# A change to a kernel

A Trainium2 kernel in raw Bass. Each change is traced through the code before it is run; then its result is given, and at the end why.

## The inputs

From the reference program:

~~~python
D_MODEL = 1024
BATCH = 1
SEQ = 512
DEPTH = 2
CHUNK = 64
N_A_LAYERS = DEPTH // 2
N_B_LAYERS = DEPTH - N_A_LAYERS
EPS = 1e-6
SGU_BLOCK = 128
SGU_WIDTH = 2 * D_MODEL
SGU_GROUPS = 8
SGU_GROUP_DIM = SGU_WIDTH // SGU_GROUPS
N_HEADS = 16
HEAD_DIM = D_MODEL // N_HEADS
Q_BLOCK = 128
N_GROUPS = 4
EXPERTS_PER_GROUP = 8
N_EXPERTS = N_GROUPS * EXPERTS_PER_GROUP
TOP_K = 2
D_EXPERT = D_MODEL // 2
EXPERT_BLOCK = 128
kernel_name = "yoco_gmlp_fox_hmoe_trunk"
_drawn_inputs = setup_inputs
def setup_inputs(seed: int = 0) -> dict:
    key = jax.random.key(seed)
    ks = jax.random.split(key, 32)
    def nrm(k, shape, scale):
        return jax.random.normal(k, shape, jnp.float32) * scale
    def gain(k, shape):
        return 1.0 + 0.02 * jax.random.normal(k, shape, jnp.float32)
    NA, NB, L = N_A_LAYERS, N_B_LAYERS, DEPTH
    return {
        "x": nrm(ks[0], (BATCH, SEQ, D_MODEL), 1.0),
        "a_norm": gain(ks[1], (NA, D_MODEL)),
        "a_w_in": nrm(ks[2], (NA, D_MODEL, 2 * SGU_WIDTH), D_MODEL ** -0.5),
        "a_b_in": nrm(ks[3], (NA, 2 * SGU_WIDTH), 0.01),
        "a_v_norm": gain(ks[4], (NA, SGU_WIDTH)),
        "a_w_s": nrm(ks[5], (NA, SGU_GROUPS, SGU_BLOCK, SGU_BLOCK), SGU_BLOCK ** -0.5),
        "a_b_s": gain(ks[6], (NA, SGU_GROUPS, SGU_BLOCK)),
        "a_w_out": nrm(ks[7], (NA, SGU_WIDTH, D_MODEL), SGU_WIDTH ** -0.5),
        "kv_norm": gain(ks[8], (D_MODEL,)),
        "kv_w": nrm(ks[9], (D_MODEL, 2 * D_MODEL + N_HEADS), D_MODEL ** -0.5),
        "kv_b_f": nrm(ks[10], (N_HEADS,), 0.01),
        "k_norm": gain(ks[11], (HEAD_DIM,)),
        "b_norm": gain(ks[12], (NB, D_MODEL)),
        "b_w_qg": nrm(ks[13], (NB, D_MODEL, 2 * D_MODEL), D_MODEL ** -0.5),
        "q_norm": gain(ks[14], (NB, HEAD_DIM)),
        "b_w_out": nrm(ks[15], (NB, D_MODEL, D_MODEL), D_MODEL ** -0.5),
        "m_norm": gain(ks[16], (L, D_MODEL)),
        "m_w_group": nrm(ks[17], (L, D_MODEL, N_GROUPS), D_MODEL ** -0.5),
        "m_b_group": nrm(ks[18], (L, N_GROUPS), 0.01),
        "m_w_expert": nrm(ks[19], (L, D_MODEL, N_EXPERTS), D_MODEL ** -0.5),
        "m_b_expert": nrm(ks[20], (L, N_EXPERTS), 0.01),
        "m_w1": nrm(ks[21], (L, N_EXPERTS, D_MODEL, D_EXPERT), D_MODEL ** -0.5),
        "m_w3": nrm(ks[22], (L, N_EXPERTS, D_MODEL, D_EXPERT), D_MODEL ** -0.5),
        "m_w2": nrm(ks[23], (L, N_EXPERTS, D_EXPERT, D_MODEL), D_EXPERT ** -0.5),
    }
def setup_inputs(seed=0):
    import zlib
    import numpy as np
    out = dict(_drawn_inputs(seed))
    spreads = {}
    factors = {'a_b_in': 2.969,
     'kv_norm': 3.213,
     'kv_b_f': 8.0,
     'k_norm': 8.0,
     'b_norm': 4.08,
     'q_norm': 5.244,
     'm_b_group': 3.181,
     'm_b_expert': 3.165}
    for name, (base, spread) in spreads.items():
        noise = np.random.default_rng([zlib.crc32(name.encode()), seed]).standard_normal(out[name].shape)
        drawn = base * np.exp(spread * noise) if base else spread * noise
        out[name] = __import__('jax').numpy.asarray(drawn.astype(out[name].dtype))
    for name, factor in factors.items():
        out[name] = (out[name] * factor).astype(out[name].dtype)
    return out
~~~

## The kernel

This version passes the check below. Parts that the changes do not touch are left out, as marked.

~~~python
from contextlib import ExitStack
import concourse.bass as bass
from concourse import mybir
F32 = mybir.dt.float32
I32 = mybir.dt.int32
BF16 = mybir.dt.bfloat16
F32R = mybir.dt.float32r
ALU = mybir.AluOpType
ACT = mybir.ActivationFunctionType
AX = mybir.AxisListType.X
P = 128
D = 1024
T = 512
NT = T // P
KD = D // P
EPS = 1e-6
# ... lines 17 to 19 left out
HEADS = 16
PAIRS = HEADS // 2
DH = D // HEADS
NG = 4
EPG = 8
NE = NG * EPG
# ... lines 26 to 28 left out
CAP = 32
CG = P // CAP
CW = D // CG
EXTRA = T // CAP - 1
SLOTS = 2 * T
MAX_ITEMS = SLOTS // CAP + NE
N_BASE = MAX_ITEMS + 4
NBUF = 3
COL = 512
# ... lines 38 to 41 left out
def trunk(nc, x_in, a_norm, a_w_in, a_b_in, a_v_norm, a_w_s, a_b_s, a_w_out, kv_norm, kv_w, kv_b_f, k_norm,
          b_norm, b_w_qg, q_norm, b_w_out, m_norm, m_w_group, m_b_group, m_w_expert, m_b_expert,
          m_w1, m_w3, m_w2, out):
    with ExitStack() as ctx:
        def sb(name, shape, dt=F32):
            return ctx.enter_context(nc.sbuf_tensor(name, shape, dt))
        def sem(name):
            return ctx.enter_context(nc.semaphore(name))
# ... lines 50 to 56 left out
        X = sb("X", [P, NT, D])
# ... lines 58 to 60 left out
        gain = sb("gain", [P, D])
        h_tok = H[:, :].rearrange("p (t g k r) -> p t g k r", t=NT, g=CG, k=KD)
        hT = H[:, :].rearrange("p (k n) -> p k n", k=KD)
        TILE = KD * COL
# ... lines 65 to 68 left out
        ring = [EB[1][:, s * TILE:(s + 1) * TILE].rearrange("p (k n) -> p k n", k=KD) for s in range(2)]
        ring_lo = [EB_r[1][:, s * TILE:(s + 1) * TILE].rearrange("p (k n) -> p k n", k=KD) for s in range(2)]
        ring_hi = [EB_r[0][:, s * TILE:(s + 1) * TILE].rearrange("p (k n) -> p k n", k=KD) for s in range(2)]
# ... lines 72 to 83 left out
        V = EB[2][:, 2 * TILE:3 * TILE].rearrange("p (t n) -> p t n", t=NT)
# ... lines 85 to 90 left out
        hrow = [scr(s * D, (s + 1) * D).rearrange("p (k q) -> p k q", k=KD) for s in range(2)]
# ... lines 92 to 102 left out
        xT = scr(CW, 2 * CW).rearrange("p (k c) -> p k c", k=KD)
# ... lines 104 to 107 left out
        S = scr(6 * CW - P, 6 * CW).rearrange("p (c j) -> p c j", c=NT)
        slot_w = scr(6 * CW, 6 * CW + MAX_ITEMS)
# ... lines 110 to 113 left out
        y_parts = SCR_r[:, Y0:Y0 + 4 * CW].rearrange("p (i k n) -> p i k n", i=2, k=2)
# ... lines 115 to 125 left out
        both = route(2 * NT * NE).rearrange("p (k t n) -> p k t n", k=2, t=NT)
# ... lines 127 to 142 left out
        pos_i = sb("pos_i", [P, 8], I32)
        slot_p = sb("slot_p", [P, 1])
        item_slot = sb("item_slot", [P, N_BASE])
        n0_i = sb("n0_i", [1, NE + 2], I32)
        ss = sb("ss", [P, NT])
        rms = sb("rms", [P, NT])
        rinv = sb("rinv", [P, NT])
        vss = sb("vss", [P, NT, 4])
        hss = sb("hss", [P, 2, 8])
        hr = sb("hr", [P, 2, 8])
        nmx = sb("nmx", [P, 3, 2])
        rsum = sb("rsum", [P, 3, 2])
        rrec = sb("rrec", [P, 3, 2])
        eps = sb("eps", [P, 1])
        cols_raw = sb("cols_raw", [N_COLS, P])
        cols = sb("cols", [P, N_COLS])
# ... lines 159 to 164 stand in the diff
        wr = sb("wr", [P, KD, NR])
        br = sb("br", [P, NR])
        ident = sb("ident", [P, P])
        tri = sb("tri", [P, P])
        tri_cap = sb("tri_cap", [NE, NE])
        tri_in = sb("tri_in", [P, P])
        ones = sb("ones", [P, P])
        ident_b = sb("ident_b", [P, P], BF16)
        mask_b = sb("mask_b", [P, P], BF16)
        iota_m = sb("iota_m", [P, NE])
        iota_c = sb("iota_c", [P, CAP])
        thr = sb("thr", [P, EXTRA + 1])
        ps_four = [ctx.enter_context(nc.psum_tensor(f"ps{i}", [P, 4 * COL], F32)) for i in range(2)]
        ps = [ps_four[i // 4][:, i % 4 * COL:(i % 4 + 1) * COL] for i in range(8)]
# ... lines 179 to 186 left out
        w_hi = sem("w_hi")
        w_lo = sem("w_lo")
        h_lo = sem("h_lo")
        acc_ready = sem("acc_ready")
        dve_step = sem("dve_step")
        act_step = sem("act_step")
        norm = {}
        for n in ("a", "kv", "b"):
# ... lines 195 to 200 stand in the diff
        a_diag = sem("a_diag")
        a_bc_done = sem("a_bc_done")
        u_scaled = sem("u_scaled")
        router_scaled = sem("router_scaled")
        router_ht_v = sem("router_ht_v")
# ... lines 206 to 219 left out
        x_moe = sem("x_moe")
# ... lines 221 to 227 left out
        end_moved = sem("end_moved")
# ... lines 229 to 231 left out
        for l in range(2):
# ... lines 233 to 236 left out
            moe[l]["w13"] = sems(f"moe{l}_w13_", NBUF)
            moe[l]["w2"] = sems(f"moe{l}_w2_", NBUF)
        v_out = sem("v_out")
# ... lines 240 to 248 left out
        f_ready = sem("f_ready")
# ... lines 250 to 277 left out
        T_V, T_U, T_O, T_K, T_VV, T_Q, T_G, T_WO = 0, 4, 8, 12, 14, 16, 18, 20
        G_V, G_U, G_K, G_VV, G_Q, G_WO = 0, 16, 32, 40, 48, 56
        def split_no(i):
            return i if i < T_G else i - (T_WO - T_G)
# ... lines 282 to 289 left out
        def slot(e):
            return (e + 1) % NBUF
        block = ctx.enter_context(nc.Block())
        @block.sync
        def _(sp):
            def load_tile(i):
# ... lines 296 to 304 left out
                sp.dma_start(ring[i % 2], tiles[i]).then_inc(tile_loaded[i % 2], 16)
# ... lines 306 to 337 left out
            for t in range(NT):
                sp.dma_start(X[:, t, :], x_in[0, t * P:(t + 1) * P, :]).then_inc(x_loaded[t], 16)
# ... lines 340 to 351 left out
            for i in range(T_K, T_K + 2):
                sp.dma_start(ring[i % 2], tiles[i]).then_inc(tile_loaded[i % 2], 16)
# ... lines 354 to 363 left out
            for t in range(NT):
                sp.wait_ge(x_moe, NT + t + 1)
                sp.dma_start(out[0, t * P:(t + 1) * P, :], X[:, t, :]).then_inc(stored, 16)
            sp.wait_ge(stored, 16 * NT)
        @block.gpsimd
        def _(pool):
# ... lines 370 to 397 left out
            g.affine_select(out=tri_cap[:, :], in_=tri_cap[:, :], compare_op=ALU.is_ge, fill=0.0, base=-1,
                            pattern=[[1, NE]], channel_multiplier=-1).then_inc(const_ready, 1)
# ... lines 400 to 403 left out
            def load_gain(n, src):
                pool.dma_start(gain[:, :], src.partition_broadcast(P)).then_inc(norm[n]["gain"], 16)
# ... lines 406 to 418 left out
            def item_tables(l):
# ... lines 420 to 423 left out
                for k in range(2):
                    g.memset(y_parts[:, :, k, :].bitcast(F32), 0.0).then_inc(m["y_lo" if k else "y_hi"], 1)
# ... lines 426 to 443 left out
            pool.dma_start(wf[:, :, :], kv_w.rearrange("(k p) n -> p k n", p=P)[:, :, 2 * D:2 * D + HEADS])\
                .then_inc(col_loaded, 16)
            pool.dma_start(bf_bc[:, :], kv_b_f.partition_broadcast(P)).then_inc(col_loaded, 16)
            for i in range(2, 4):
                pool.wait_ge(z_ready, 4 * (i - 1) + 1)
                pool.dma_start(b_v[i % 2], a_b_in[0, WIDTH + COL * i:WIDTH + COL * (i + 1)].partition_broadcast(P))\
                    .then_inc(bv_loaded[i % 2], 16)
            load_router(0)
            pool.wait_ge(norm["a"]["hrow"], NT)
            load_gain("kv", kv_norm)
            pool.wait_ge(wst_ready, 2)
            scale_router(0)
            item_tables(0)
# ... lines 457 to 462 stand in the diff
        @block.scalar
        def _(act):
            a = nc.scalar
            done = [0]
            def then(ins):
                done[0] += 1
                ins.then_inc(act_step, 1)
                act.wait_ge(act_step, done[0])
            def block_stats(n, t, ready):
                act.wait_ge(*ready(t))
                then(a.activation(junk, X[:, t, :], ACT.Square, accum_out=ss[:, t:t + 1]))
                a.activation(rms[:, t:t + 1], ss[:, t:t + 1], ACT.Sqrt, bias=eps[:, :], scale=1.0 / D)\
                    .then_inc(norm[n]["rms"], 1)
            def row_sums(n, ready):
                for t in range(NT):
                    block_stats(n, t, ready)
            def turned_hi(n, t):
                for h in range(2):
                    act.wait_ge(norm[n]["tr"], 2 * t + h + 1)
                    a.activation(hT_hi[:, 4 * h:4 * h + 4, t * P:(t + 1) * P],
                                 turn_bank(n, t, h)[:, :].rearrange("p (k n) -> p k n", k=4), ACT.Copy)\
                        .then_inc(norm[n]["ht"], 1)
# ... lines 485 to 487 left out
            def split_hi(j, loads, q0=0, q1=4):
                act.wait_ge(tile_loaded[j], 16 * loads)
                for q in range(q0, q1):
                    a.activation(ring_hi[j][:, 2 * q:2 * q + 2, :], ring[j][:, 2 * q:2 * q + 2, :], ACT.Copy)\
                        .then_inc(w_hi, 1)
            def split_tile(i, q0=0, q1=4):
                split_hi(i % 2, i // 2 + 1, q0, q1)
            def moe_act(l, ready):
                m = moe[l]
                for t in range(NT):
                    act.wait_ge(*ready(t))
                    done[0] += 1
                    a.activation(router_junk, X[:, t, :], ACT.Square, accum_out=ss[:, t:t + 1]).then_inc(act_step, 1)
                    if t >= 2:
                        act.wait_ge(m["logits"], t - 1)
                    act.wait_ge(norm[f"m{l}"]["tr"], 2 * t + 2)
                    a.activation(hTc[t % 2][:, 4:8, :], ps[3][:, :].rearrange("p (k n) -> p k n", k=4), ACT.Copy)\
                        .then_inc(norm[f"m{l}"]["ht"], 1)
                    act.wait_ge(act_step, done[0])
                    a.activation(rms[:, t:t + 1], ss[:, t:t + 1], ACT.Sqrt, bias=eps[:, :], scale=1.0 / D)\
                        .then_inc(norm[f"m{l}"]["rms"], 1)
                    act.wait_ge(router_rinv, NT * l + t + 1)
                    a.activation(h_tok[:, t], X[:, t, :].rearrange("p (g r k) -> p g k r", g=CG, k=KD), ACT.Copy,
                                 scale=rinv[:, t:t + 1]).then_inc(router_rows, 1)
# ... lines 512 to 516 left out
                total = act.value_load(n0_i[0:1, NE:NE + 1], min_val=1, max_val=MAX_ITEMS)
                act.wait_ge(slot_w_done, 2 * l + 1)
                a.activation(slot_w, ps[6][:, 0:MAX_ITEMS], ACT.Copy).then_inc(slot_w_done, 1)
                act.wait_ge(slot_w_done, 2 * l + 2)
                with act.Fori(0, total) as n:
# ... lines 522 to 524 left out
                    a.activation(y_parts[:, bass.ds(n & 1, 1), 0, :], ps[2][:, CW:2 * CW].unsqueeze(1), ACT.Copy,
                                 scale=slot_w[:, bass.ds(n, 1)]).then_inc(m["y_hi"], 1)
            act.dma_start(gain[:, :], a_norm[0].partition_broadcast(P)).then_inc(norm["a"]["gain"], 16)
            act.wait_ge(const_ready, 6)
            a.activation(junk[:, 0:1], eps[:, :], ACT.Sqrt).then_inc(act_step, 1)
# ... lines 530 to 534 left out
            with act.Fori(0, 2) as r:
                for j in range(2):
                    for t in range(NT):
# ... lines 538 to 541 left out
                        a.activation(junk[:, 0:COL], v_t, ACT.Square,
                                     accum_out=vss[:, t, bass.ds(r * 2 + j, 1)]).then_inc(vr_ready, 1)
# ... lines 544 to 546 left out
            then(a.activation(rms[:, :], ss[:, :], ACT.Sqrt, bias=eps[:, :], scale=1.0 / WIDTH))
            a.activation(junk[:, 0:1], rms[:, 0:1], ACT.Copy).then_inc(vr_ready, 1)
            act.wait_ge(wst_ready, 2)
            for c in range(NC):
                g = G_U + c
                act.wait_ge(u_scaled, c + 1)
                a.activation(u_tmp[c % 4], u_tmp[c % 4], ACT.Gelu_apprx_tanh, bias=b_u[:, c:c + 1])\
                    .then_inc(u_ready, 1)
                if c % 4 == 1:
                    split_tile(T_U + c // 4 + 1)
# ... lines 557 to 570 stand in the diff
                    act.wait_ge(acc_ready, g + 1)
                    if q >= 2:
# ... lines 573 to 579 stand in the diff
                    if j in splits:
                        split_tile(splits[j])
                put_heads(r, 7, gain_col, dst)
            def put_heads(r, j, gain_col, dst):
                q = 8 * r + j
                t, c = j % NT, 4 * (j // NT)
                act.wait_ge(kn_tr, q + 1)
                a.activation(dst[:, c:c + 4, t * P:(t + 1) * P],
# ... lines 588 to 594 stand in the diff
            split_tile(T_VV + 1)
            split_tile(T_Q)
            transposed_rows("b")
            act.wait_ge(cumT_done, 1)
            a.activation(junk[0:HEADS, 0:T], ps[6][0:HEADS, :], ACT.Copy, scale=-1.0).then_inc(ncum_ready, 1)
            act.wait_ge(ncum_ready, 1)
            act.dma_start(ncum_rows, junk[0:HEADS, 0:T]).then_inc(ncum_stored, 16)
# ... lines 602 to 610 left out
            for u in range(PAIRS * NT + 2):
                if u < PAIRS * NT:
                    w = (u % NT + 1) * P
                    for h in range(2):
                        act.wait_ge(s_max, 2 * u + h + 1)
                        a.activation(Pr[:, u % 3, h, 0:w], Pr[:, u % 3, h, 0:w], ACT.Exp, scale=-1.0,
                                     bias=nmx[:, u % 3, h:h + 1],
# ... lines 618 to 620 left out
                if u < PAIRS * NT and u % NT == NT - 1:
                    c = u // NT
                    act.wait_ge(g_done, c + 1)
                    a.activation(GT[:, c, :], ps[7][:, :], ACT.Tanh, scale=0.5).then_inc(g_out, 1)
# ... lines 625 to 637 left out
        def _(dve):
            v = nc.vector
            done = [0]
            def then(ins):
                done[0] += 1
                ins.then_inc(dve_step, 1)
                dve.wait_ge(dve_step, done[0])
            def scaled_rows(n, dst, stats=True, combine=None, after=None, blocks=range(NT)):
                m = norm[n]
                dve.wait_ge(m["gain"], 16)
                for t in blocks:
                    if combine is not None:
                        combine(t)
                    if stats:
                        dve.wait_ge(m["rms"], t + 1)
                        then(v.reciprocal(rinv[:, t:t + 1], rms[:, t:t + 1]))
                    if dst is hrow and t >= 2:
                        dve.wait_ge(m["tr"], 2 * t - 2)
                    if dst is hrow:
                        v.scalar_tensor_tensor(hrow[t % 2].rearrange("p k q -> p (k q)"), X[:, t, :], rinv[:, t:t + 1],
                                               gain[:, :], ALU.mult, ALU.mult).then_inc(m["hrow"], 1)
                    else:
                        v.scalar_tensor_tensor(h_tok[:, t], X[:, t, :].rearrange("p (q k) -> p k q", k=KD),
                                               rinv[:, t:t + 1], gain[:, :].rearrange("p (q k) -> p k q", k=KD),
                                               ALU.mult, ALU.mult).then_inc(m["hrow"], 1)
                    if after is not None and t >= 1:
                        after(t - 1)
            def rows_lo(n, t):
                for h in range(2):
                    dve.wait_ge(norm[n]["ht"], 2 * t + h + 1)
                    v.tensor_tensor(hT_lo[:, 4 * h:4 * h + 4, t * P:(t + 1) * P],
                                    turn_bank(n, t, h)[:, :].rearrange("p (k n) -> p k n", k=4),
                                    hT_hi[:, 4 * h:4 * h + 4, t * P:(t + 1) * P].bitcast(F32), ALU.subtract).then_inc(h_lo, 1)
            def split_lo(j, number, q0=0, q1=4):
                for q in range(q0, q1):
                    dve.wait_ge(w_hi, 4 * number + q + 1)
                    v.tensor_tensor(ring_lo[j][:, 2 * q:2 * q + 2, :], ring[j][:, 2 * q:2 * q + 2, :],
                                    ring_hi[j][:, 2 * q:2 * q + 2, :].bitcast(F32), ALU.subtract).then_inc(w_lo, 1)
            def split_tile(i, q0=0, q1=4):
                split_lo(i % 2, split_no(i), q0, q1)
            def bc(ap, n):
                return ap.unsqueeze(2).to_broadcast([P, NT, n])
            def over_t(ap, n):
                return ap.unsqueeze(1).to_broadcast([P, NT, n])
# ... lines 682 to 687 left out
            def select(n, m, k, link):
# ... lines 689 to 692 left out
                v.tensor_tensor(S, eqs[:, 0], eqs[:, 1], ALU.add).then_inc(m["sel"], 1)
            def moe_dve(l):
# ... lines 695 to 698 left out
                v.tensor_tensor(ohg, glog, bc(gmax, NG), ALU.subtract).then_inc(route_exp_in, 1)
# ... lines 700 to 705 left out
                v.tensor_tensor(msum, oh[0], oh[1], ALU.add).then_inc(lists_in, 1)
                v.tensor_tensor(dexp, m2, m1, ALU.subtract).then_inc(route_exp_in, 1)
# ... lines 708 to 713 left out
                v.tensor_copy(cntb[0:NE, :], cn[0:NE, 1:2].to_broadcast([NE, P])).then_inc(lists_in, 1)
# ... lines 715 to 721 left out
                v.tensor_copy(n0_i[0:1, 0:NE + 1], ps[6][0:1, 8:8 + NE + 1]).then_inc(m["tables"], 1)
                slots_at = ps[5][:, 0:NT * NE].unsqueeze(1).to_broadcast([P, 2, NT * NE])
                then(v.tensor_tensor(both.rearrange("p k t n -> p k (t n)"), both.rearrange("p k t n -> p k (t n)"),
                                     slots_at, ALU.mult))
                v.tensor_reduce(pos[:, :], both.rearrange("p k t n -> p (k t) n"), AX, ALU.add).then_inc(pos_ready, 1)
# ... lines 727 to 731 left out
                then(v.tensor_tensor(pos_item, pos[:, :], pos_slot, ALU.subtract))
                v.tensor_tensor(slot_hot, pos_slot.unsqueeze(2).to_broadcast([P, 2 * NT, CAP]),
                                iota_c[:, :].unsqueeze(1).to_broadcast([P, 2 * NT, CAP]), ALU.is_equal).then_inc(hot, 1)
                then(v.tensor_tensor(item_hot, pos_item.unsqueeze(2).to_broadcast([P, 2 * NT, MAX_ITEMS]),
                                     item_slot[:, 2:2 + MAX_ITEMS].unsqueeze(1).to_broadcast([P, 2 * NT, MAX_ITEMS]),
# ... lines 737 to 743 stand in the diff
                    dve.wait_ge(m["xg"], n + 1)
                    v.tensor_tensor(xT, xg, gpk[:, l, :].unsqueeze(2).to_broadcast([P, KD, CAP]), ALU.mult)\
                        .then_inc(m["xT"], 1)
                def spread_tokens(dst, which, items, link, ready):
                    toks = [pos_row[:, k, bass.ds(which * 2 * P, 2 * P)] for k in range(2)]
                    for i in range(2):
                        link(v.tensor_scalar(dst[:, i, :], toks[0], item_slot[:, bass.ds(items[i] + 2, 1)], None,
                                             ALU.is_equal), i)
                    for i in range(2):
                        v.scalar_tensor_tensor(dst[:, i, :], toks[1], item_slot[:, bass.ds(items[i] + 2, 1)],
                                               dst[:, i, :].bitcast(F32), ALU.is_equal, ALU.add).then_inc(ready, 1)
                turn_item(0)
                select(1, m, 0, lambda ins, k: then(ins))
                dve.wait_ge(slot_w_done, 2 * l + 1)
                for k in range(2):
                    dve.wait_ge(row_done, 2 * l + k + 1)
                    then(v.tensor_scalar(pos_row[:, k, :], ps[(4, 7)[k]][:, :], slot_p[:, :], None, ALU.subtract))
                spread_tokens(spread_end, 0, (total - 2 + (total & 1), total - 1 + (total & 1)), lambda ins, i: then(ins),
# ... lines 762 to 778 stand in the diff
                        if k >= 2:
# ... lines 780 to 792 stand in the diff
                X_t = X[:, t, :].rearrange("p (g n) -> p g n", g=CG)
                v.tensor_tensor(X_t, X_t, moved[1 - t // 2][:, :, t % 2, :], ALU.add).then_inc(x_moe, 1)
            def router_blocks(l, add):
                m = moe[l]
                def logits_of(t):
                    dve.wait_ge(m["logits"], t + 1)
                    then(v.scalar_tensor_tensor(lg[:, t, :], logit_bank[l][:, t * NR:(t + 1) * NR], rinv[:, t:t + 1],
                                                br[:, :], ALU.mult, ALU.add))
                dve.wait_ge(col_loaded, 16 * N_COL_LOADS)
                dve.wait_ge(m["router_loaded"], 64)
                for t in range(NT):
                    add(1, t)
                    if t >= 1:
                        logits_of(t - 1)
                    dve.wait_ge(norm[f"m{l}"]["tr"], 2 * t + 1)
                    v.tensor_copy(hTc[t % 2][:, 0:4, :], ps[2][:, :].rearrange("p (k n) -> p k n", k=4))\
                        .then_inc(router_ht_v, 1)
                    dve.wait_ge(norm[f"m{l}"]["rms"], t + 1)
                    v.reciprocal(rinv[:, t:t + 1], rms[:, t:t + 1]).then_inc(router_rinv, 1)
# ... lines 812 to 817 left out
            dve.wait_ge(norm["a"]["gain"], 16)
            for t in range(NT):
                dve.wait_ge(x_loaded[t], 16)
                if t >= 2:
                    dve.wait_ge(norm["a"]["tr"], 2 * t - 2)
                v.tensor_tensor(hrow[t % 2].rearrange("p k q -> p (k q)"), X[:, t, :], gain[:, :], ALU.mult)\
                    .then_inc(norm["a"]["hrow"], 1)
# ... lines 825 to 828 left out
            for t in range(NT):
                dve.wait_ge(norm["a"]["rms"], t + 1)
                v.reciprocal(rinv[:, t:t + 1], rms[:, t:t + 1]).then_inc(a_rinv, 1)
            dve.wait_ge(a_rinv, NT)
            dve.wait_ge(norm["a"]["tr"], 2 * NT)
            for t in range(NT):
                v.tensor_scalar(a_diag_rows[:, t, :], ident[:, :], rinv[:, t:t + 1], None, ALU.mult).then_inc(a_diag, 1)
# ... lines 836 to 852 left out
            v.tensor_reduce(ss[:, :], vss[:, :, :], AX, ALU.add).then_inc(wsts_ready, 1)
# ... lines 854 to 856 left out
            for t in range(NT):
                v.tensor_scalar(wsTs[:, t], wsT, rinv[:, t:t + 1], None, ALU.mult).then_inc(wsts_ready, 1)
# ... lines 859 to 861 left out
            def scale_u(c):
                dve.wait_ge(acc_ready, G_U + c + 1)
                v.tensor_tensor(u_tmp[c % 4], ps[(G_U + c) % 2][:, :], rinv_bc, ALU.mult).then_inc(u_scaled, 1)
# ... lines 865 to 874 left out
            for c in range(NC):
# ... lines 876 to 882 left out
                v.tensor_tensor(vg_lo[c // 8][:, :, c % 8 * P:(c % 8 + 1) * P], u3, hi.bitcast(F32), ALU.subtract)\
                    .then_inc(gated, 1)
                if 2 <= c < NC - 2:
                    scale_u(c + 2)
                    if (c + 2) % 4 == 1:
                        split_tile(T_U + (c + 2) // 4 + 1)
            split_tile(T_O + 1)
            split_tile(T_O + 2)
            def add_mixed(n, t):
                if t < NT:
                    dve.wait_ge(out_done, 8 * n + 4 + t + 1)
                    v.tensor_tensor(X[:, t, n * COL:(n + 1) * COL], X[:, t, n * COL:(n + 1) * COL], ps[4 + t][:, :],
                                    ALU.add).then_inc(x_mixed, 1)
            for t in range(NT):
                add_mixed(0, t)
# ... lines 898 to 918 stand in the diff
                    dve.wait_ge(sq_ready, q + 1)
                    v.tensor_reduce(hss[:, q % 2, :], sq[q % 2].rearrange("p (h d) -> p h d", h=8), AX, ALU.add)\
                        .then_inc(hss_ready, 1)
                    dve.wait_ge(hrms_ready, q + 1)
                    then(v.reciprocal(hr[:, q % 2, :], hr[:, q % 2, :]))
                    if q >= 2:
                        dve.wait_ge(kn_tr, q - 1)
                    v.tensor_tensor(kn[q % 2].rearrange("p (h d) -> p h d", h=8),
                                    ps[g % 2][:, :].rearrange("p (h d) -> p h d", h=8),
                                    hr[:, q % 2, :].unsqueeze(2).to_broadcast([P, 8, DH]), ALU.mult)\
                        .then_inc(kn_ready, 1)
                    if j in splits:
                        split_tile(splits[j])
# ... lines 932 to 946 stand in the diff
                    dve.wait_ge(f_ln, 1)
                    v.tensor_tensor(lf[:, 0, :], lf[:, 2, :], lf[:, 1, :], ALU.subtract).then_inc(lf_ready, 1)
                if j == 6:
                    scaled_rows("b", hrow, stats=False, blocks=(0, 1))
            scaled_rows("b", hrow, stats=False, combine=lambda t: rows_lo("b", 0) if t == NT - 1 else None,
                        blocks=(2, 3))
# ... lines 953 to 955 left out
            v.tensor_copy(lf[:, 1, :], ps[7][:, 0:NT * HEADS]).then_inc(cum_ready, 1)
            then(v.tensor_scalar(kq_gain[:, 1:2], kq_gain[:, 1:2], DH ** -0.5, None, ALU.mult))
            head_norms(1, G_Q, {1: T_Q + 1})
            n_units = PAIRS * NT
            for u in range(n_units + 4):
                if u < n_units:
                    i, c = u % NT, u // NT
                    w = (i + 1) * P
                    if c == 0:
                        dve.wait_ge(acc_ready, G_Q + 8)
                        v.tensor_tensor(hT[:, 2 * i:2 * i + 2, :], hT_hi[:, 2 * i:2 * i + 2, :].bitcast(F32),
                                        hT_lo[:, 2 * i:2 * i + 2, :].bitcast(F32), ALU.add).then_inc(h_lo, 1)
# ... lines 968 to 979 left out
                if 1 <= u <= n_units:
# ... lines 981 to 984 left out
                    for h in range(2):
                        v.tensor_scalar(Pr[:, q % 3, h, 0:w], Pr[:, q % 3, h, 0:w], rrec[:, q % 3, h:h + 1], 0.5,
                                        ALU.mult, ALU.mult).then_inc(p_ready, 1)
# ... lines 988 to 993 left out
                if u >= 4 and (u - 4) % NT == NT - 1:
# ... lines 995 to 999 left out
                    v.tensor_tensor(GT_lo[:, c, :], QT[:, c, :], GT_hi[:, c, :].bitcast(F32), ALU.subtract).then_inc(o_gated, 1)
            def add_attended(n, t):
                if t < NT:
                    g = G_WO + 4 * n + t
                    dve.wait_ge(acc_ready, g + 1)
                    v.tensor_tensor(X[:, t, n * COL:(n + 1) * COL], X[:, t, n * COL:(n + 1) * COL], ps[g % 2][:, :],
                                    ALU.add).then_inc(x_attn, 1)
# ... lines 1007 to 1015 left out
        def _(pe):
# ... lines 1017 to 1023 left out
                return mm(o, left[1], right[0], start=False, stop=stop)
            def h_part(k, t=None):
                at_t = slice(0, T) if t is None else slice(t * P, (t + 1) * P)
                return hT_hi[:, k, at_t], hT_lo[:, k, at_t]
            def w_part(j, k, a=0, b=COL):
# ... lines 1029 to 1035 stand in the diff
                    if t >= TURN[n]:
                        pe.wait_ge(h_lo, H_LO[n] + 2 * (t - TURN[n]) + h + 1)
                    for j in range(4):
                        last = nc.tensor.transpose(turn_bank(n, t, h)[:, j * P:(j + 1) * P],
                                                   hrow[t % 2][:, 4 * h + j, :], ident[:, :])
                    last.then_inc(norm[n]["tr"], 1)
            def turn_router_rows(l, t):
                m = moe[l]
                pe.wait_ge(x_mixed if l == 0 else x_attn, NT + t + 1)
                for h in range(2):
                    if t >= 1:
                        pe.wait_ge(*((router_ht_v, NT * l + t) if h == 0 else (norm[f"m{l}"]["ht"], t)))
                    for j in range(4):
                        k = 4 * h + j
                        last = nc.tensor.transpose(ps[2 + h][:, j * P:(j + 1) * P], X[:, t, k * P:(k + 1) * P],
                                                   ident[:, :])
                    last.then_inc(norm[f"m{l}"]["tr"], 1)
            def router_logits(l, t):
# ... lines 1054 to 1056 left out
                for k in range(KD):
                    if k == 0:
                        pe.wait_ge(router_ht_v, NT * l + t + 1)
                    if k == 4:
                        pe.wait_ge(norm[f"m{l}"]["ht"], t + 1)
# ... lines 1062 to 1091 left out
            def moe_pe(l):
# ... lines 1093 to 1108 left out
                def move(banks, sides):
                    for t in range(2):
                        for i in range(2):
                            for k in range(2):
                                for g in range(CG):
                                    rows = slice(g * CAP, (g + 1) * CAP)
                                    last = mm(moved[banks][:, g, t, :], sides[rows, i, t * P:(t + 1) * P],
                                              y_parts[rows, i, k, :], start=i == 0 and k == 0, stop=i == 1 and k == 1)
                    return last
                def move_items(n):
                    pe.wait_ge(m["spread"], 2 * n + 2)
                    pe.wait_ge(m["y_hi"], n + 1)
                    pe.wait_ge(m["y_lo"], n + 1)
                    pe.wait_ge(m["added"], n + 1)
                    move(1, spread).then_inc(m["moved"], 1)
                def gather(n):
                    pe.wait_ge(m["sel"], n + 1)
                    for c in range(NT):
                        for g in range(CG):
# ... lines 1128 to 1135 stand in the diff
                            for g in range(CG):
                                last = mm(ps[0][g * CAP:(g + 1) * CAP, 0:2 * P].rearrange("p (w n) -> p w n", w=2),
# ... lines 1138 to 1144 stand in the diff
                            for g in range(CG):
                                last = mm(ps[2][g * CAP:(g + 1) * CAP, CW:2 * CW], hidT[:, c, :],
                                          w2_sb[s][:, c, g * CW:(g + 1) * CW], start=c == 0, stop=c == KE - 1)
                        last.then_inc(m["down"], 1)
                def start_of(e):
                    return pe.value_load(n0_i[0:1, bass.ds(e, 1)], min_val=0, max_val=MAX_ITEMS - 1)
                def end_of(e):
                    return pe.value_load(n0_i[0:1, bass.ds(e + 1, 1)], min_val=1, max_val=MAX_ITEMS)
                keep_busy(7, 10)
                pe.wait_ge(m["tables"], 1)
                first_end = pe.value_load(n0_i[0:1, 1:2], min_val=1, max_val=MAX_ITEMS)
                pe.wait_ge(router_rows, NT * l + NT)
                gather(0)
# ... lines 1158 to 1164 left out
                for i in range(2 * NT):
                    for g in range(CG):
                        last = mm(ps[6][g * CAP:(g + 1) * CAP, 0:MAX_ITEMS], slot_hot[:, i, :], item_hot[:, i, :],
                                  start=i == 0, stop=i == 2 * NT - 1)
                last.then_inc(slot_w_done, 1)
                expert(slot(0), 1, 0, first_end)
                with pe.Fori(0, (NE - 2) // NBUF) as r:
                    ended = start_of(r * NBUF + 1)
# ... lines 1173 to 1185 stand in the diff
                move(0, spread).then_inc(end_moved, 1)
            pe.wait_ge(const_ready, 6)
            for t in range(NT):
                transpose_dense_rows("a", t)
                keep_busy(1, (0, 4, 6, 16)[t])
            with pe.Fori(0, 2) as r:
                for j in range(2):
                    for t in range(NT):
# ... lines 1194 to 1196 left out
                        for k in range(KD):
                            if t == 0 and k % 2 == 0:
                                pe.wait_ge(w_lo, 8 * r + 4 * j + k // 2 + 1)
# ... lines 1200 to 1238 left out
                            last = split_product(ps[4 + t][:, :], (vg_hi[:, t, kc * P:(kc + 1) * P],
                                                                   vg_lo[c][:, t, k * P:(k + 1) * P]),
                                                 w_part(i % 2, k), c == 0 and k == 0, c == 1 and k == KD - 1)
                        last.then_inc(out_done, 1)
            router_end(0)
            moe_pe(0)
            for t in range(2):
                transpose_dense_rows("kv", t)
            keep_busy(0, 12)
            def turn_heads(q):
                pe.wait_ge(kn_ready, q + 1)
                if q >= 2:
                    pe.wait_ge(kn_out, q - 1)
                for c in range(4):
                    last = nc.tensor.transpose(ps[4 + q % 2][:, c * P:(c + 1) * P], kn[q % 2][:, c * P:(c + 1) * P],
                                               ident[:, :])
                last.then_inc(kn_tr, 1)
            def project_heads(n, i0, g0, r, bank_free):
                for i in range(2):
                    for t in range(NT):
# ... lines 1259 to 1262 left out
                        for k in range(KD):
                            if n == "kv" and i == 0 and t + 2 < NT and k == 4:
# ... lines 1265 to 1274 left out
            def free_vv(g):
                j = g - G_VV
                pe.wait_ge(*((kn_ready, 7 + j) if j < 2 else (v_out, j - 1)))
            def free_q(g):
                j = g - G_Q
                pe.wait_ge(*((v_out, 7 + j) if j < 2 else (kn_ready, 8 + j - 1)))
# ... lines 1281 to 1391 left out
~~~

## The check

Each version is built for the chip and then run in the instruction-level simulator with its race detector on. The run must end, and the outputs must be finite and agree with the reference within bounds. A version can fail by a data race, a semaphore race, a deadlock, NaN or inf, wrong values, a read of memory that it has not written, or a refusal by the build. The simulator fills memory that was never written with NaN and refuses most reads of bytes that still belong to an earlier tile.

## Change 1, to the kernel above

~~~diff
--- before.py
+++ after.py
@@ -159,6 +159,7 @@
         b_u, v_gain, kq_gain = cols[:, 0:NC], cols[:, NC:2 * NC], cols[:, 2 * NC:2 * NC + 2]
         m_gain = [cols[:, 2 * NC + 2 + l * KD:2 * NC + 2 + (l + 1) * KD] for l in range(2)]
         gpk = sb("gpk", [P, 2, KD])
+        k_eps = sb("k_eps", [P, NT])
         wf = sb("wf", [P, KD, HEADS])
         bf_bc = sb("bf_bc", [P, HEADS])
         lf = sb("lf", [P, 3, NT * HEADS])
@@ -195,6 +196,8 @@
             norm[n] = {k: sem(f"{n}_{k}") for k in ("gain", "hrow", "tr", "ht")}
             if n != "b":
                 norm[n]["rms"] = sem(f"{n}_rms")
+        kv_split = sem("kv_split")
+        kv_rinv = sem("kv_rinv")
         for n in ("m0", "m1"):
             norm[n] = {k: sem(f"{n}_{k}") for k in ("rms", "tr", "ht")}
         a_rinv = sem("a_rinv")
@@ -457,6 +460,10 @@
             pool.wait_ge(moe[0]["xg"], 1)
             load_router(1)
             scale_router(1)
+            for q in range(4):
+                pool.wait_ge(w_hi, 4 * split_no(T_K) + q + 1)
+                g.tensor_tensor(ring_lo[0][:, 2 * q:2 * q + 2, :], ring[0][:, 2 * q:2 * q + 2, :],
+                                ring_hi[0][:, 2 * q:2 * q + 2, :].bitcast(F32), ALU.subtract).then_inc(kv_split, 1)
             pool.wait_ge(norm["kv"]["hrow"], NT)
             load_gain("b", b_norm[0])
             item_tables(1)
@@ -557,14 +564,15 @@
             for i in range(T_O + 1, T_K):
                 split_tile(i)
             moe_act(0, lambda t: (x_mixed, 4 + t + 1))
-            for t in range(2):
-                block_stats("kv", t, lambda t: (x_moe, t + 1))
-            turned_hi("kv", 0)
-            split_tile(T_K)
-            for t in range(1, NT):
-                if t + 1 < NT:
-                    block_stats("kv", t + 1, lambda t: (x_moe, t + 1))
+            split_tile(T_K, 0, 2)
+            then(a.activation(rms[:, 0:1], eps[:, :], ACT.Sqrt))
+            for t in range(NT):
                 turned_hi("kv", t)
+                if t == 0:
+                    split_tile(T_K, 2, 4)
+                else:
+                    block_stats("kv", t - 1, lambda t: (x_moe, t + 1))
+            block_stats("kv", NT - 1, lambda t: (x_moe, t + 1))
             def head_norms(r, g0, gain_col, dst, splits):
                 for j in range(8):
                     g, q = g0 + j, 8 * r + j
@@ -573,7 +581,9 @@
                         act.wait_ge(hss_ready, q - 1)
                     a.activation(sq[q % 2], ps[g % 2][:, :], ACT.Square).then_inc(sq_ready, 1)
                     act.wait_ge(hss_ready, q + 1)
-                    a.activation(hr[:, q % 2, :], hss[:, q % 2, :], ACT.Sqrt, bias=eps[:, :], scale=1.0 / DH)\
+                    act.wait_ge(kv_rinv, NT + 1)
+                    a.activation(hr[:, q % 2, :], hss[:, q % 2, :], ACT.Sqrt, scale=1.0 / DH,
+                                 bias=eps[:, :] if r else k_eps[:, j % NT:j % NT + 1])\
                         .then_inc(hrms_ready, 1)
                     if j >= 1:
                         put_heads(r, j - 1, gain_col, dst)
@@ -588,7 +598,7 @@
                              ps[4 + q % 2][:, :].rearrange("p (c n) -> p c n", c=4), ACT.Copy,
                              scale=kq_gain[:, gain_col:gain_col + 1]).then_inc(kn_out, 1)
             head_norms(0, G_K, 0, KT, {0: T_K + 1, 5: T_VV})
-            act.wait_ge(f_ready, 1)
+            act.wait_ge(f_ready, NT)
             then(a.activation(lf[:, 1, :], lf[:, 0, :], ACT.Abs))
             then(a.activation(lf[:, 1, :], lf[:, 1, :], ACT.Exp, scale=-1.0))
             a.activation(lf[:, 1, :], lf[:, 1, :], ACT.Ln, bias=1.0).then_inc(f_ln, 1)
@@ -737,7 +747,7 @@
                                      ALU.is_equal))
                 v.tensor_tensor(item_hot, item_hot, w12[:, :].unsqueeze(2).to_broadcast([P, 2 * NT, MAX_ITEMS]),
                                 ALU.mult).then_inc(hot, 1)
-                total = dve.value_load(n0_i[0:1, NE:NE + 1], min_val=1, max_val=MAX_ITEMS)
+                total = dve.value_load(n0_i[0:1, NE:NE + 1], min_val=NE, max_val=MAX_ITEMS)
                 def turn_item(n):
                     dve.wait_ge(m["gath"], n + 1)
                     v.transpose(xg.rearrange("p k c -> p (k c)"), ps[1][:, 0:CW]).then_inc(m["xg"], 1)
@@ -762,17 +772,26 @@
                               end_spread)
                 dve.wait_ge(slot_w_done, 2 * l + 2)
                 v.memset(cn[:, 0:1], 0.0).then_inc(m["added"], 1)
-                with dve.Fori(0, total) as n:
+                def gate_item(n):
                     dve.wait_ge(m["silu"], n + 1)
                     v.tensor_tensor(hid.rearrange("p (c r) -> p r c", c=KE), silu.rearrange("p (r c) -> p r c", c=KE),
                                     ps[0][:, P:2 * P].rearrange("p (r c) -> p r c", c=KE), ALU.mult).then_inc(m["hid"], 1)
                     dve.wait_ge(m["hid"], n + 1)
                     v.transpose(hidT.rearrange("p k c -> p (k c)"), hid).then_inc(m["hidT"], 1)
+                def add_items(n):
                     dve.wait_ge(m["moved"], n + 1)
                     for t in range(2):
                         X_t = X[:, bass.ds((n & 1) * 2 + t, 1), :].rearrange("p a (g n) -> p (a g) n", g=CG)
                         add = v.tensor_tensor(X_t, X_t, moved[1][:, :, t, :], ALU.add)
                     add.then_inc(m["added"], 1)
+                def rest_of_rows(n):
+                    dve.wait_ge(m["y_hi"], n + 2)
+                    v.scalar_tensor_tensor(y_parts[:, bass.ds(n & 1, 1), 1, :], ps[2][:, CW:2 * CW].unsqueeze(1),
+                                           slot_w[:, bass.ds(n, 1)], y_parts[:, bass.ds(n & 1, 1), 0, :].bitcast(F32),
+                                           ALU.mult, ALU.subtract).then_inc(m["y_lo"], 1)
+                with dve.Fori(0, total - 1) as n:
+                    gate_item(n)
+                    add_items(n)
                     turn_item(n + 1)
                     def link(ins, k):
                         ins.then_inc(m["step"], 1)
@@ -780,13 +799,13 @@
                             dve.wait_ge(m["step"], 4 * n + k)
                     spread_tokens(spread, (n + 1) & 1, (n - 1 + ((n + 1) & 1), n - 1 + (n & 1)),
                                   lambda ins, i: link(ins, i + 1), m["spread"])
-                    dve.wait_ge(m["y_hi"], n + 2)
-                    v.scalar_tensor_tensor(y_parts[:, bass.ds(n & 1, 1), 1, :], ps[2][:, CW:2 * CW].unsqueeze(1),
-                                           slot_w[:, bass.ds(n, 1)], y_parts[:, bass.ds(n & 1, 1), 0, :].bitcast(F32),
-                                           ALU.mult, ALU.subtract).then_inc(m["y_lo"], 1)
+                    rest_of_rows(n)
                     select(n + 2, m, 0, lambda ins, k: link(ins, k + 2))
+                gate_item(total - 1)
+                add_items(total - 1)
                 spread_tokens(spread, 1, (total - (total & 1), total - 2 + ((total + 1) & 1)), lambda ins, i: then(ins),
                               end_spread)
+                rest_of_rows(total - 1)
             def add_moved(l, t):
                 m = moe[l]
                 dve.wait_ge(end_moved, 2 * l + t // 2 + 1)
@@ -898,21 +917,31 @@
             split_tile(T_O + 3)
             router_blocks(0, add_mixed)
             moe_dve(0)
+            dve.wait_ge(norm["kv"]["gain"], 16)
+            def gained_row(t):
+                dve.wait_ge(x_moe, t + 1)
+                if t == 1:
+                    dve.wait_ge(end_moved, 2)
+                if t >= 2:
+                    dve.wait_ge(norm["kv"]["tr"], 2 * t - 2)
+                v.tensor_tensor(hrow[t % 2].rearrange("p k q -> p (k q)"), X[:, t, :], gain[:, :], ALU.mult)\
+                    .then_inc(norm["kv"]["hrow"], 1)
             for t in range(2):
                 add_moved(0, t)
-            dve.wait_ge(x_moe, 2)
-            scaled_rows("kv", hrow, blocks=(0,))
+                gained_row(t)
             for t in range(2, NT):
                 add_moved(0, t)
-            dve.wait_ge(x_moe, NT)
-            scaled_rows("kv", hrow, blocks=(1,))
-            split_tile(T_K, 0, 2)
             rows_lo("kv", 0)
-            split_tile(T_K, 2, 4)
+            gained_row(2)
             rows_lo("kv", 1)
+            gained_row(3)
             for t in range(2, NT):
-                scaled_rows("kv", hrow, blocks=(t,))
                 rows_lo("kv", t)
+            for t in range(NT):
+                dve.wait_ge(norm["kv"]["rms"], t + 1)
+                v.reciprocal(rinv[:, t:t + 1], rms[:, t:t + 1]).then_inc(kv_rinv, 1)
+            v.tensor_scalar(k_eps[:, :], ss[:, :], EPS / D, EPS * EPS, ALU.mult, ALU.add).then_inc(kv_rinv, 1)
+            dve.wait_ge(kv_rinv, NT + 1)
             def head_norms(r, g0, splits):
                 for j in range(8):
                     g, q = g0 + j, 8 * r + j
@@ -932,15 +961,16 @@
             head_norms(0, G_K, {0: T_K + 1, 5: T_VV})
             dve.wait_ge(f_done, 1)
             f3 = lf[:, 0, :].rearrange("p (t n) -> p t n", t=NT)
-            v.tensor_tensor(f3, ps[6][:, 0:NT * HEADS].rearrange("p (t n) -> p t n", t=NT),
-                            over_t(bf_bc[:, :], HEADS), ALU.add).then_inc(f_ready, 1)
-            dve.wait_ge(f_ready, 1)
+            for t in range(NT):
+                v.scalar_tensor_tensor(f3[:, t, :], ps[6][:, t * HEADS:(t + 1) * HEADS], rinv[:, t:t + 1], bf_bc[:, :],
+                                       ALU.mult, ALU.add).then_inc(f_ready, 1)
+            dve.wait_ge(f_ready, NT)
             then(v.tensor_scalar(lf[:, 2, :], lf[:, 0, :], 0.0, None, ALU.min))
             for j in range(8):
                 g = G_VV + j
                 dve.wait_ge(acc_ready, g + 1)
-                v.tensor_copy(V[:, j % NT, (j // NT) * COL:(j // NT + 1) * COL], ps[g % 2][:, :])\
-                    .then_inc(v_out, 1)
+                v.tensor_scalar(V[:, j % NT, (j // NT) * COL:(j // NT + 1) * COL], ps[g % 2][:, :],
+                                rinv[:, j % NT:j % NT + 1], None, ALU.mult).then_inc(v_out, 1)
                 if j % 4 == 1:
                     split_tile(T_VV + j // 4 + 1)
                 if j == 3:
@@ -1029,7 +1059,10 @@
                 return ring_hi[j][:, k, a:b], ring_lo[j][:, k, a:b]
             def wait_split(i, k, first_group):
                 if first_group and k % 2 == 0:
-                    pe.wait_ge(w_lo, 4 * split_no(i) + k // 2 + 1)
+                    if i == T_K:
+                        pe.wait_ge(kv_split, k // 2 + 1)
+                    else:
+                        pe.wait_ge(w_lo, 4 * (split_no(i) - (i > T_K)) + k // 2 + 1)
             def transpose_dense_rows(n, t):
                 pe.wait_ge(norm[n]["hrow"], t + 1)
                 for h in range(2):
@@ -1128,8 +1161,11 @@
                             last = mm(ps[1][g * CAP:(g + 1) * CAP, 0:CW], S[:, c, :],
                                       H[:, c * D + g * CW:c * D + (g + 1) * CW], start=c == 0, stop=c == NT - 1)
                     last.then_inc(m["gath"], 1)
-                def expert(s, loads, r0, r1):
+                def expert(s, loads, r0, r1, gather_first=False):
                     with pe.Fori(r0, r1) as n:
+                        if gather_first:
+                            pe.wait_ge(m["xT"], n + 1)
+                            gather(n + 1)
                         pe.wait_ge(m["w13"][s], 32 * loads)
                         pe.wait_ge(m["xT"], n + 1)
                         for k in range(KD):
@@ -1138,7 +1174,8 @@
                                           xT[:, k, :], w13_sb[s][:, :, k, g * P:(g + 1) * P], start=k == 0, stop=k == KD - 1)
                         last.then_inc(m["up"], 1)
                         move_items(n)
-                        gather(n + 1)
+                        if not gather_first:
+                            gather(n + 1)
                         pe.wait_ge(m["hidT"], n + 1)
                         pe.wait_ge(m["w2"][s], 16 * loads)
                         for c in range(KE):
@@ -1173,13 +1210,12 @@
                     for s in range(NBUF):
                         first, ended = ended, end_of(r * NBUF + s + 1)
                         expert(slot(s + 1), r + (s + 1) // NBUF + 1, first, ended)
-                total = pe.value_load(n0_i[0:1, NE:NE + 1], min_val=1, max_val=MAX_ITEMS)
+                total = pe.value_load(n0_i[0:1, NE:NE + 1], min_val=NE, max_val=MAX_ITEMS)
                 keep_busy(0, 12, CW)
-                expert(slot(NE - 1), (NE - 1) // NBUF + 1, start_of(NE - 1), total)
+                expert(slot(NE - 1), (NE - 1) // NBUF + 1, start_of(NE - 1), total, gather_first=True)
                 pe.wait_ge(m["y_hi"], total + 1)
                 pe.wait_ge(m["y_lo"], total + 1)
                 pe.wait_ge(m["added"], total + 1)
-                pe.wait_ge(m["xT"], total + 1)
                 pe.wait_ge(end_spread, 4 * l + 2)
                 move(1, spread_end).then_inc(end_moved, 1)
                 pe.wait_ge(end_spread, 4 * l + 4)
~~~

### Trace

1. Hunks in order.
 - New SBUF tile `k_eps` [P, NT], 16 bytes a partition.
 - New semaphores `kv_split`, `kv_rinv`.
 - Pool takes the low half of tile T_K: ring[0], ring_hi[0], ring_lo[0], waits `w_hi`, increments `kv_split`.
 - ACT: kv statistics move behind the turned copies; a dummy Sqrt writes rms[:, 0:1]; head_norms waits `kv_rinv` and takes bias `k_eps`; `f_ready` becomes NT.
 - DVE: `total` min_val becomes NE; the item loop runs total - 1 trips with a peeled tail.
 - DVE: kv rows become X * gain only, interleaved with add_moved; then rinv, k_eps; rinv goes into the forget logits and V.
 - PE: `wait_split` uses `kv_split` for T_K and subtracts one tile afterwards; the last expert gathers first; the wait on xT total+1 goes.

2. Algebra. With rinv left out, k is larger by 1/rinv. The head norm needs mean(k^2) + EPS/rinv^2 = mean(k^2) + EPS*(ss/D + EPS). `k_eps` is ss*EPS/D + EPS*EPS, indexed by j % NT, which is the token block t. V and the logits are multiplied by rinv of the same block. The values agree. `k_eps` reads ss after `norm["kv"]["rms"]` reaches 4, and each Sqrt behind that count follows a `then` on the Square that wrote ss. ACT reads `k_eps` after `kv_rinv` 5.

3. Tile T_K = 12. Twelve tiles before it give w_hi 48, so Pool waits 49 to 52, which the ACT quarters supply in order. Can this stall? Quarters 2 and 3 follow turned_hi("kv", 0), which needs only block 0's transposes, and DVE waits nowhere on `kv_split`. The next Pool work, load_gain("b"), waits for kv hrow 4 anyway. PE waits 1 to 4 at k = 0, 2, 4, 6. For tile 13, DVE's w_lo stands at 48 before it, and 4*(13-1)+1 = 49 matches. Pool's operands are all SBUF. The Trainium skill does not say anything about F32R outputs on that engine.

4. Item loop, semaphore counts for total = N. xT: turn_item(0), then trips 0..N-2 make N; PE's greatest wait is n+1 = N. sel: items 0, 1 and 2..N make N+1; gather(N) waits N+1. added: memset plus N gives N+1, which is awaited. y_lo: one from the memset plus N-1 in the loop plus the tail gives N+1. spread loses exactly the pair that was made on the old last trip. move_items(N-1) needs 2N, and the old trip N-1 produced its pair after waiting for that move, so the pair was never needed.

5. Does gather-first close a cycle? gather(n+1) needs sel n+2, made at the end of DVE trip n-1, after y_hi n+1, which needs down(n-1). PE has issued that already. Its write of ps[1] follows xT n+1, so the transpose that reads ps[1] is over. In the tail, `spread` is rewritten after `moved` N, when PE has finished reading it. The minimum NE fits `first_end` with min_val=1, which implies an item for expert 0 whatever the routing; the table build itself is left out.

6. The dummy Sqrt on rms[:, 0:1]: the last DVE reader was router_blocks, and ACT has waited `router_rinv`. Ordered.

7. Rows and moved sums. New DVE order: add_moved(0,0), gained_row(0), add_moved(0,1), gained_row(1). After gained_row(0), hrow is 1. PE after moe_pe(0) runs `transpose_dense_rows("kv", 0)`, whose waits are `pe.wait_ge(norm[n]["hrow"], t + 1)`, hence 1, and an `h_lo` wait only when `t >= TURN[n]`. Into which banks does it write, and is add_moved(0,1) done with them?

8. The definition of turn_bank is left out, so the banks have to come from the printed lines. `moved[banks][:, g, t, :]` holds 4 groups x 2 blocks x 256 fp32 = 2048 columns, four whole banks. In the item loop ps[0], ps[1] and ps[2] are busy beside moved[1], so moved[1] is ps 4..7. move(0, spread) is issued with no wait on the reads of moved[1], so moved[0] must be the other four, ps 0..3. Together they cover all eight banks, and any bank for block 0's transposes belongs to one of them.

9. Which one? In the passing order, add_moved(0,0) and (0,1) came first, then row 0, then add_moved 2 and 3, which read moved[0] after hrow 1 was given out. Had block 0's turn banks lain in ps 0..3, PE would already have been unordered against those reads. An h_lo wait cannot have supplied the order: kv's own h_lo increments need these transposes first. So block 0's turn banks lie in ps 4..7, in moved[1], which the old order had read completely before hrow 1.

10. New order on those banks: add_moved(0,0) reads moved[1][:, :, 0, :], gained_row(0) gives hrow 1, and only then add_moved(0,1) reads moved[1][:, :, 1, :]. Each bank holds both t halves of one g, so that read touches all of ps 4..7. PE, released at hrow 1, writes 512 columns into each of two of those banks. The added `dve.wait_ge(end_moved, 2)` comes after add_moved(0,1) and holds only hrow[1]. Nothing on PE waits for x_moe 2.

11. Effect: a PE write and a DVE read of the same bank and quadrants, unordered. The Trainium skill's PSUM page says such a pair is not arbitrated and raises a collision, with wrong data read. The transposes can also overwrite sums before they are added to X block 1.

12. Remaining places. gained_row(2) and (3) wait tr 2 and 4 for the hrow slots, and follow add_moved(3). ACT's block_stats wait x_moe per block. `f_ready` counts 4 per run and is awaited as 4. Nothing else disagrees.

13. Weighing: the counts and algebra close. The fault is the early hrow 1, which lets block 0's transposes into moved[1]'s banks while add_moved(0,1) has still to read them. It is unordered on every run, so the race detector should report it ahead of any value comparison. The doubt left is that turn_bank is inferred, not printed.

Verdict before the run: it fails with a data race (chance of passing: 12 in 100).

### Result

The version failed with a data race.

~~~text
PsumBankConflict: PSUM bank conflict (core 0): PE WRITE(ps1) and the earlier DVE READ(ps1) both use PSUM bank 4, partitions 0-31, and nothing orders them: the earlier instruction is DVE instruction #924 and engine PE is only synchronized with DVE instructions through #923.
Prior Instruction I-2238 : DVE TensorTensor wait:S[end_moved]>=1 out=[dt.float32@X_set+1024:[[4096, 128], [1, 1024]]] in=[dt.float32@X_set+1024:[[4096, 128], [1, 1024]], dt.float32@ps1_set+256:[[2048, 128], [512, 4], [1, 256]]] op=AluOpType.add  update:S[x_moe]++1
Current Instruction I-5621 :  PE Matmult wait:S[kv_hrow]>=1 out=[dt.float32@ps1_set:[[2048, 128], [1, 128]]] in=[dt.float32@ident_set:[[128, 128], [1, 128]], dt.float32@SCR_set:[[5120, 128], [1, 128]]] start_tensor_calc=True stop_tensor_calc=True is_transpose=True tile_size=(128, 128) tile_position=(0, 0) 
~~~

## Trying a fix

Step 10 found this: DVE #924 is `add_moved(0, 1)`, reading bank 4; PE's transpose waits only `kv_hrow` 1, hence #923. Both block adds must precede `gained_row(0)`. Likewise, `keep_busy(0, 12)`, likely writing ps[0], follows `kv_hrow` 2, so `gained_row(1)` belongs after `add_moved(0, 3)`.

~~~diff
--- before.py
+++ after.py
@@ -929,7 +929,8 @@
             for t in range(2):
                 add_moved(0, t)
-                gained_row(t)
+            gained_row(0)
             for t in range(2, NT):
                 add_moved(0, t)
+            gained_row(1)
             rows_lo("kv", 0)
             gained_row(2)
~~~

Row 0 now follows both reads of moved[1], and row 1 both reads of moved[0], as in the passing kernel. No count changes, and no wait is moved ahead of what supplies it: row 2 still needs only tr 2. The doubt lies in what the first race hid: left-out waits on `w_lo`, Pool's split of T_K, and the peeled item loop's orderings in layer 1. That leaves a moderate risk. Chance of passing: 80 in 100.

The patched version passed the check.

The run confirms that the reported pair is ordered, and the patched version passed; it was not run on a chip. This cures the fault and gives up two overlaps of PE with DVE: the transposes of row 0 beside `add_moved(0, 1)`, and those of row 1 beside the adds of blocks 2 and 3. "Both block adds must precede `gained_row(0)`" is too strong: a PE wait for `x_moe` 2 before block 0's transposes would also order the pair. Delaying row 1 rests on a guess at `keep_busy`, untested alone.

## Why change 1 failed

The message names the unordered pair, and the Trainium skill's PSUM page gives the rule: a TensorE write and a VectorE read in one bank and quadrant are not arbitrated. A chip could raise PSUM_COLLISION with wrong data read, and unread sums could be overwritten.

Before the change, both adds and `dve.wait_ge(x_moe, 2)` preceded row 0, and `dve.wait_ge(x_moe, NT)` preceded row 1.

The trace in hindsight. The forecast before the run was right. Steps 7 to 11 decided it, and step 10 named the very pair. Steps 8 and 9 inferred the turn banks because `turn_bank` is left out; the message confirms bank 4 for the first transpose.

Step 12, "Nothing else disagrees", may be false. In the change `gained_row(1)` precedes `add_moved(0, 2)`, so no printed line orders `keep_busy(0, 12)` after the `moved[0]` reads. The bank it writes and the value of `TURN` are not printed, and no run shows this second conflict; the patched version restores the order.

Step 4 assumed left-out lines for the first `sel` and `spread` increments; its totals N, N+1 and 2N recount correctly. The patched version's pass leaves the counts without a simulator objection.

To carry over. When a change moves an increment earlier among PSUM accesses, list every PE write that the increment releases, directly or by queue order, and check that each access by another engine to the same bank and quadrant is still ordered against that write, on the side that the data needs.
